# A change to a kernel

A Trainium2 kernel in raw Bass. Each change is traced through the code before it is run; then its result is given, and at the end why.

## The inputs

From the reference program:

~~~python
D_MODEL = 1024
BATCH = 1
SEQ = 512
DEPTH = 1
HEAD_DIM = 64
DIL_GROUPS = ((128, 1), (512, 4), (2048, 16))
N_DIL_GROUPS = 3
A_HEADS_PER_GROUP = 4
A_HEADS = N_DIL_GROUPS * A_HEADS_PER_GROUP
A_WIDTH = A_HEADS * HEAD_DIM
A_OUT = A_HEADS_PER_GROUP * HEAD_DIM
SB_HEADS = 8
SB_WIDTH = SB_HEADS * HEAD_DIM
BLOCK = 128
ROPE_THETA = 10000.0
MEM_LEN = 256
X_HEADS = 4
X_HEAD_DIM = 128
X_WIDTH = X_HEADS * X_HEAD_DIM
D_FF = ((8 * D_MODEL // 3 + 127) // 128) * 128
CONV_WIDTH = 3
EPS = 1e-6
IN_COLS = 3 * A_WIDTH + 3 * SB_WIDTH + 2 * D_MODEL
DEPTH_2 = 2
CHUNK = 64
N_MIXERS = 2
N_A_LAYERS = (DEPTH_2 + 1) // 2
N_B_LAYERS = DEPTH_2 // 2
N_VRES = max(N_B_LAYERS - 1, 0)
PLE_DIM = 256
D_FF_2 = 2816
RMS_EPS = 1e-6
GMLP_BLOCK = 128
GMLP_WIDTH = 2 * D_MODEL
GMLP_GROUPS = 8
GMLP_GROUP_DIM = GMLP_WIDTH // GMLP_GROUPS
LN_EPS = 1e-5
RWKV_HEAD_DIM = 64
RWKV_HEADS = D_MODEL // RWKV_HEAD_DIM
DECAY_LORA = 64
AAA_LORA = 64
MV_LORA = 32
GATE_LORA = 160
GN_EPS = 64e-5
def setup_inputs(seed=0):
    out = dict(first_inputs(seed))
    for name, value in second_inputs(seed + 1).items():
        if name != "x":
            out[name + "_2"] = value
    return out
def setup_inputs(seed=0):
    import zlib
    import numpy as np
    out = dict(_drawn_inputs(seed))
    spreads = {}
    factors = {'ln_mix_g': 3.902,
     'b_gate': 8.0,
     'ln_x_g': 8.0,
     'ln_mem_g': 8.0,
     'conv_b': 18.885,
     'a_b_in_2': 2.805,
     'b_a0_2': 2.688,
     'b_k_k_2': 64.0,
     'ln_ffn_g': 8.0}
    for name, (base, spread) in spreads.items():
        noise = np.random.default_rng([zlib.crc32(name.encode()), seed]).standard_normal(out[name].shape)
        drawn = base * np.exp(spread * noise) if base else spread * noise
        out[name] = __import__('jax').numpy.asarray(drawn.astype(out[name].dtype))
    for name, factor in factors.items():
        out[name] = (out[name] * factor).astype(out[name].dtype)
    return out
~~~

## The kernel

This version passes the check below. Parts that the changes do not touch are left out, as marked.

~~~python
from contextlib import ExitStack
import numpy as np
import concourse.bass as bass
from concourse import mybir
P = 128
T = 512
TB = T // P
D = 1024
KD = D // P
MEM = 256
FF = 2816
KF = FF // P
HALF = KF // 2
SLOT = 2048
HD = 64
# ... lines 16 to 23 left out
EPS, LN_EPS, GN_EPS = 1e-6, 1e-5, 64e-5
# ... lines 25 to 45 left out
VEC = {}
# ... lines 47 to 91 left out
class Steps:
    def __init__(self, sem, total=0):
        self.sem, self.total = sem, total
        self.base = self.per = 0
    def stage(self, per, units):
        self.base, self.per = self.total, per
        self.total += per * units
    def after(self, unit, step):
        return unit * self.per + (self.base + step)
    def before(self, unit, lag, step):
        return unit * self.per + (self.base + step - lag * self.per)
class Named(Steps):
    def __init__(self, sem, names, units, lead=False):
        Steps.__init__(self, sem, len(names) if lead else 0)
        self.names = names
        self.stage(len(names), units)
        self.next = 0
    def one(self, name):
        assert self.names[self.next % self.per] == name, (name, self.names[self.next % self.per])
        self.next += 1
        return 1
    def done(self, unit, name):
        return self.after(unit, self.names.index(name) + 1)
    def before_done(self, unit, name):
        return self.before(unit, 1, self.names.index(name) + 1)
# ... lines 117 to 120 left out
def _build(nc, io, ctx, stop):
# ... lines 122 to 138 left out
    xh = place("xh", [P, KD, T], F32R)
    xl = place("xl", [P, KD, T], F32R)
    vec = place("vec", [P, NVEC])
    const = place("const", [P, NCONST])
    rs = place("rs", [P, T])
    stats = place("stats", [P, 12])
    tmp = place("tmp", [P, 4, T])
# ... lines 146 to 148 left out
    KB = 1024
# ... lines 150 to 155 left out
    ps = ctx.enter_context(nc.psum_tensor("ps", [P, 8, T], F32))
    def table(name):
        return const[:, CONST[name]:CONST[name] + P]
    def col(name, n, count=1):
        return vec[:, VEC[name] + n:VEC[name] + n + count]
    def sem(name):
        return ctx.enter_context(nc.semaphore(name))
# ... lines 163 to 180 left out
    def load(sp, name, k, slot):
        source = io[name][k] if isinstance(k, int) else io[name][bass.ds(k, 1)].rearrange("a p w -> p (a w)")
# ... lines 183 to 199 left out
    def linear(name, kt, cols, xs, act_part=None, dve_part=None, steps=(0, 0), halves=False, token_major=0,
               last_rows=P, norms=None, sums=False):
# ... lines 202 to 218 left out
        with nc.Block(f"linear_{name}", no_gpsimd_drain=True) as block:
            @block.sync
            def _(sp):
                def body(i, u):
                    sp.wait_ge(lo_ready, i + (a + u + 1))
                    load(sp, name, i + (u + 2), (a + u) % 2)
                inside = max(count - 2, 0) // 2 * 2
                paired_loop(sp, inside, body)
                for n in range(a + inside, a + count):
                    if n + 2 < len(order):
                        sp.wait_ge(lo_ready, n + 1)
                        load(sp, *order[n + 2], n % 2)
# ... lines 231 to 258 left out
            def _(act):
                if norms:
                    norms.act(act)
                engine_loop(act, "hi", act_part)
            @block.vector
            def _(dve):
                if norms:
                    norms.dve(dve)
                if sums:
                    nc.vector.memset(rs[:, :], 0.0).then_inc(cleared.sem, 1)
                    dve.wait_ge(cleared.sem, cleared.after(0, 1))
                engine_loop(dve, "lo", dve_part)
            @block.tensor
            def _(pe):
                def multiply(u, half, m, t, fresh):
                    slot = (a + u * per + half) % 2
                    b, o = bank(u, m)
                    hi, lo = xs(t + half * kt)
# ... lines 277 to 322 left out
    x_split = lambda t: (xh[:, t, :], xl[:, t, :])
    class Pass:
        def __init__(self, number, source, gain, split=None, plain=None, onto=False, n_tok=T):
            self.source, self.gain, self.split, self.plain, self.onto, self.n_tok = source, gain, split, plain, onto, n_tok
            self.sums = ps[:, 7 - 5 * number, 0:n_tok // P]
            self.scale = ps[:, 6 - 3 * number, 0:n_tok]
            self.mean, self.root, self.inverse = (stats[:, 4 * n:4 * n + n_tok // P] for n in range(3))
            self.by = "tensor" if number else "before" if summed[0] else "vector"
            summed[0] = False
            self.at = {}
            for s, n in ((n_square, 0 if self.by == "before" else KD), (n_add, KD - 1 if self.by == "vector" else 0),
                         (n_sum, KD if self.by == "tensor" else 1), (n_mean, 1), (n_root, 1), (n_scale, 2), (n_spread, 1),
                         (n_value, KD), (n_onto, KD if onto else 0), (n_high, KD if split else 0),
                         (n_low, KD if split else 0)):
                self.at[s] = s.total
                s.total += n
# ... lines 339 to 374 left out
        def dve(self, dve):
# ... lines 376 to 393 left out
            for t in range(KD):
# ... lines 395 to 399 left out
                else:
                    value = self.scratch(2 + t % 2) if self.split else self.plain[:, t, :]
# ... lines 402 to 407 left out
        def add(self, dve, t):
            self.wait(dve, n_value, t + 1)
            nc.vector.scalar_tensor_tensor(h[:, t, :], self.scratch(2 + t % 2), vec[:, self.gain + t:self.gain + t + 1],
                                           h[:, t, :], ALU.mult, ALU.add).then_inc(n_onto.sem, 1)
        def low(self, dve, t):
            self.wait(dve, n_high, t + 1)
            hi, lo = self.split(t)
            nc.vector.tensor_tensor(lo, self.scratch(2 + t % 2), hi.bitcast(F32), ALU.subtract).then_inc(n_low.sem, 1)
    class Norms:
        def __init__(self, *passes):
            wanted = [dict(source=y, gain=g, onto=True) for y, g in pending] + list(passes)
            del pending[:]
            self.passes = [Pass(n, **p) for n, p in enumerate(wanted)]
        def act(self, act):
            for n, p in enumerate(self.passes):
                p.act(act, self.passes[n - 1] if n else None)
        def pe(self, pe):
            for p in self.passes:
                p.pe(pe)
        def dve(self, dve):
            for p in self.passes:
                p.dve(dve)
        def wait_tile(self, pe, t):
            self.passes[-1].wait_result(pe, t)
        def run(self, name):
            with nc.Block(f"norm_{name}", no_gpsimd_drain=True) as block:
                @block.scalar
                def _(act):
                    self.act(act)
                @block.tensor
                def _(pe):
                    self.pe(pe)
                @block.vector
                def _(dve):
                    self.dve(dve)
    summed = [False]
    pending = []
# ... lines 445 to 462 stand in the diff
            @block.sync
            def _(sp):
                for dst, src in pairs:
                    sp.dma_start(dst, src).then_inc(loaded, 16)
                sp.wait_ge(loaded, loads[0])
    def to_tiles(buf, blocks, scale=None):
        def part(dve, k, products, u):
            for m in range(blocks):
                dst = tile(buf, k * blocks + m)
                last = (nc.vector.tensor_copy(dst, products[m]) if scale is None else
                        nc.vector.tensor_scalar(dst, products[m], scale, None, ALU.mult))
            last.then_inc(psum_read.sem, 1)
        return part
    def onto_h(blocks):
        def part(dve, k, products, u):
            for m in range(blocks):
                dst = tile(h, k * blocks + m)
                last = nc.vector.tensor_tensor(dst, products[m], dst, ALU.add)
            last.then_inc(psum_read.sem, 1)
        return part
    def summing(move, buf, blocks):
        lag = 2 if blocks <= 2 else 1
        def dve_part(dve, k, products, u):
            move(dve, k, products, u)
            for m in range(blocks):
                dve.wait_ge(act_steps.sem, act_steps.after(k, m + 1))
                dve.wait_ge(dve_steps.sem, dve_steps.after(k, m))
                nc.vector.tensor_tensor(rs[:, :], rs[:, :], tmp[:, (u % lag * blocks + m) % 4, :],
                                        ALU.add).then_inc(dve_steps.sem, 1)
        def act_part(act, k, products, u):
            act.wait_ge(psum_read.sem, psum_read.after(k, 1))
            for m in range(blocks):
                act.wait_ge(dve_steps.sem, dve_steps.after(k, m - 3) if m >= 4 else dve_steps.before(k, lag, blocks))
                nc.scalar.activation(tmp[:, (u % lag * blocks + m) % 4, :], tile(buf, k * blocks + m),
                                     ACT.Square).then_inc(act_steps.sem, 1)
        return dict(dve_part=dve_part, act_part=act_part, steps=(blocks, blocks), sums=True)
    def to_tokens(buf, blocks):
        def part(act, k, products, u):
            src = ps[:, 4 * u:4 * u + (blocks + 1) // 2, :].rearrange("p b (t c) -> p (b t) c", c=256)
            dst = buf[:, :, k * 256:(k + 1) * 256] if isinstance(k, int) else buf[:, :, bass.ds(k * 256, 256)]
            nc.scalar.copy(dst, src).then_inc(psum_read.sem, 1)
# ... lines 504 to 507 left out
        def _(sp):
            load(sp, *order[0], 0)
            load(sp, *order[1], 1)
            sp.dma_start(h[:, :, :], io["x"]).then_inc(loaded, 16)
            sp.dma_start(vec[:, :], io["vec"]).then_inc(loaded, 16)
            sp.dma_start(const[:, :], io["const"]).then_inc(loaded, 16)
            sp.wait_ge(loaded, loads[0])
        @block.tensor
        def _(pe):
            pe.sem_inc(chunks_used, 2)
        @block.vector
        def _(dve):
            dve.sem_inc(psum_read.sem, 2)
            dve.sem_inc(dve_steps.sem, 8)
            dve.wait_ge(loaded, loads[0])
            halves = vec[:, VEC["norm"]:VEC["norm"] + 16 * KD].rearrange("p (a n) -> p a n", n=4 * KD)[:, :, KD:2 * KD]
            nc.vector.tensor_scalar(halves, halves, 0.5, None, ALU.mult)
            split_lo(dve, 0, 0, SLOT)
        @block.scalar
        def _(act):
            act.sem_inc(act_steps.sem, 8)
            split_hi(act, 0, 16, 0, SLOT)
    def done(name):
        if stop == name and pending:
            Norms().run("stop")
        return stop == name
# ... lines 534 to 541 left out
    def rotate(first_tile):
        def part(dve, k, products, u):
            one, two = products
# ... lines 545 to 560 left out
    SCALE = HD ** -0.5
# ... lines 562 to 582 left out
    with nc.Block("dilated_attention", no_gpsimd_drain=True) as block:
# ... lines 584 to 626 left out
        def _(dve):
# ... lines 628 to 653 left out
            def low(u):
                j, b = units[u]
                rows, cols = slice(HD * (j % 2), HD * (j % 2) + HD), slice(b * P, (b + 1) * P)
                dve.wait_ge(da_high.sem, da_high.after(u, 1))
                nc.vector.tensor_tensor(ya_l[rows, j // 2, cols], ps[rows, 7, 0:P], ya_h[rows, j // 2, cols].bitcast(F32),
                                        ALU.subtract).then_inc(da_low.sem, 1)
# ... lines 660 to 666 left out
        def _(act):
            def exps(u):
                n = offsets(units[u][1])[3]
                act.wait_ge(da_max.sem, da_max.after(u, 2))
                nc.scalar.activation(masked[:, u % 2, 0:n], masked[:, u % 2, 0:n], ACT.Exp, bias=stat[:, u % 2, 1:2],
                                     scale=SCALE, accum_out=stat[:, u % 2, 2:3]).then_inc(da_exp.sem, 1)
# ... lines 673 to 709 left out
    with nc.Block("stick_breaking", no_gpsimd_drain=True) as block:
# ... lines 711 to 722 left out
            def after(hd):
                pe.wait_ge(sb_cut.sem, sb_cut.after(hd, 4))
                if hd:
                    pe.wait_ge(sb_arg.sem, sb_arg.after(hd - 1, 3))
                for c in range(TB):
                    b, o = BANK[c]
                    for c2 in range(c, TB):
                        n = T - c2 * P
                        last = nc.tensor.matmul(ps[:, 3 + b, o + (c2 - c) * P:o + (c2 - c) * P + n],
                                                table("later" if c2 == c else "ones"), soft[:, SB[c2]:SB[c2] + n],
                                                start=(c2 == c), stop=(c2 == TB - 1), skip_group_check=True)
                last.then_inc(sb_after.sem, 1)
# ... lines 735 to 774 left out
        def _(dve):
            for hd in range(SBH):
# ... lines 777 to 780 left out
                nc.vector.scalar_tensor_tensor(soft[:, :], z[:, :], 0.0, keep[:, :], ALU.max,
                                               ALU.add).then_inc(sb_keep.sem, 1)
# ... lines 783 to 786 left out
                nc.vector.scalar_tensor_tensor(stick[:, :], z[:, :], 0.0, keep[:, :], ALU.min,
                                               ALU.subtract).then_inc(sb_self.sem, 1)
                dve.wait_ge(sb_self.sem, sb_self.after(hd, 1))
                dve.wait_ge(sb_after.sem, sb_after.after(hd, 1))
                for b, o, n in LINES:
                    nc.vector.tensor_tensor(stick[:, o:o + n], stick[:, o:o + n], ps[:, 3 + b, 0:n],
                                            ALU.subtract).then_inc(sb_arg.sem, 1)
                dve.wait_ge(sb_arg.sem, sb_arg.after(hd, 3))
                for c in range(TB):
                    nc.vector.tensor_tensor(stick[:, SB[c]:SB[c] + P], stick[:, SB[c]:SB[c] + P], table("causal"),
                                            ALU.add).then_inc(sb_arg.sem, 1)
                dve.wait_ge(sb_high.sem, sb_high.after(hd, 1))
                nc.vector.tensor_tensor(yb_l[lane(hd), hd // 2, :], ps[lane(hd), 6 + hd % 2, :],
                                        yb_h[lane(hd), hd // 2, :].bitcast(F32), ALU.subtract).then_inc(sb_low.sem, 1)
# ... lines 801 to 803 left out
    mix = area("mix", [P, KD, T], 64 * KB)
    def gate(act, k, products, u):
        for m in range(2):
            last = nc.scalar.activation(tile(gates, k * 2 + m), products[m], ACT.Sigmoid, bias=vcol("b_gate", k * 2 + m))
        last.then_inc(psum_read.sem, 1)
    def gated_a(dve, k, products, u):
        for m in range(KD):
            last = nc.vector.tensor_tensor(mix[:, m, :], products[m], gates[:, m, :], ALU.mult)
        last.then_inc(psum_read.sem, 1)
    def gated_b(dve, k, products, u):
        for m in range(4):
            last = nc.vector.tensor_tensor(tmp[:, m, :], products[m], gates[:, KD + 4 * k + m, :], ALU.mult)
        last.then_inc(psum_read.sem, 1)
        dve.wait_ge(psum_read.sem, psum_read.after(k, 1))
        for m in range(4):
            last = nc.vector.tensor_tensor(mix[:, 4 * k + m, :], mix[:, 4 * k + m, :], tmp[:, m, :], ALU.add)
        last.then_inc(dve_steps.sem, 1)
        dve.wait_ge(dve_steps.sem, dve_steps.after(k, 1))
# ... lines 822 to 829 stand in the diff
    mem_h, mem_l = area("mem_h", [P, KD, MEM], 8 * KB, F32R), area("mem_l", [P, KD, MEM], 16 * KB, F32R)
    xk, xv = area("xk", [P, XH, MEM], 24 * KB), area("xv", [P, 2, XH * P], 28 * KB)
    xq = area("xq", [P, XH, T], 32 * KB)
    xo_h, xo_l = area("xo_h", [P, XH, T], 40 * KB, F32R), area("xo_l", [P, XH, T], 48 * KB, F32R)
# ... lines 834 to 838 left out
    linear("xk", KD, 256, mem_split, dve_part=to_tiles(xk, 2),
           norms=split_norm(VEC["ln_mem"], mem, mem_split, n_tok=MEM))
    linear("xv", KD, 256, mem_split, act_part=to_tokens(xv, 2), token_major=2)
    linear("xq", KD, 256, x_split, dve_part=to_tiles(xq, 2), norms=split_norm(VEC["ln_x"]))
    XSCALE = P ** -0.5
# ... lines 844 to 847 left out
    with nc.Block("cross_attention", no_gpsimd_drain=True) as block:
# ... lines 849 to 899 left out
        def _(act):
            def exps(u):
# ... lines 902 to 904 left out
                nc.scalar.activation(xe[:, u % 2, :], ps[:, u % 2, 0:MEM], ACT.Exp, bias=stat[:, u % 2, 1:2],
                                     scale=XSCALE, accum_out=stat[:, u % 2, 2:3]).then_inc(da_exp.sem, 1)
# ... lines 907 to 932 left out
    def swiglu_dve(dve, k, products, u):
        dve.wait_ge(act_steps.sem, act_steps.after(k, 1))
        dve.wait_ge(dve_steps.sem, dve_steps.before(k, 2, 2))
        nc.vector.tensor_tensor(tmp[:, 2 + u, :], products[1], tmp[:, u, :], ALU.mult).then_inc(dve_steps.sem, 1)
# ... lines 937 to 941 left out
    def conv_dve(dve, k, products, u):
# ... lines 943 to 946 left out
        for side in range(2):
            nc.vector.tensor_scalar(conv[:, side, :], products[side], tap(side, 2), vcol("conv_b", k + side * KF),
                                    ALU.mult, ALU.add).then_inc(dve_steps.sem, 1)
        for back in (1, 2):
            for side in range(2):
                dve.wait_ge(dve_steps.sem, dve_steps.after(k, 2 * back - 1 + side))
                nc.vector.scalar_tensor_tensor(conv[:, side, back:T], products[side][:, 0:T - back], tap(side, 2 - back),
                                               conv[:, side, back:T], ALU.mult, ALU.add).then_inc(dve_steps.sem, 1)
        dve.wait_ge(dve_steps.sem, dve_steps.after(k, 6))
        dve.wait_ge(act_steps.sem, act_steps.after(k, 1))
        nc.vector.tensor_tensor(tmp[:, 2 + u, :], conv[:, 1, :], tmp[:, u, :], ALU.mult).then_inc(dve_steps.sem, 1)
# ... lines 958 to 960 left out
    def conv_act(act, k, products, u):
        act.wait_ge(dve_steps.sem, dve_steps.after(k, 5))
        nc.scalar.activation(tmp[:, u, :], conv[:, 0, :], ACT.Silu).then_inc(act_steps.sem, 1)
        hidden_act(act, k, u, 7)
    linear("up_c", KD, 256, x_split, act_part=conv_act, dve_part=conv_dve, steps=(2, 8),
           norms=split_norm(VEC["ln_ffn"]))
    linear("down_c", HALF, P, hid_split, halves=True, **summing(onto_h(1), h, 1))
    def gain(layer, n):
        return VEC["norm"] + (layer * 8 + n) * KD
    def feed_forward(layer, n, before=()):
        linear(f"up_{layer}{n}", KD, 256, x_split, act_part=swiglu_act, dve_part=swiglu_dve, steps=(2, 2),
               norms=split_norm(gain(layer, 4 * n), before=before))
        linear(f"down_{layer}{n}", HALF, P, hid_split, halves=True, **summing(to_tiles(ybuf, 1), ybuf, 1))
        pending.append((ybuf, gain(layer, 4 * n + 1)))
    pt = area("pt", [P, 2, T], 16 * KB)
    pt_h, pt_l = area("pt_h", [P, 2, T], 20 * KB, F32R), area("pt_l", [P, 2, T], 24 * KB, F32R)
# ... lines 977 to 983 stand in the diff
            last.then_inc(psum_read.sem, 1)
        def proj_part(dve, k, products, u):
            for m in range(KD):
# ... lines 987 to 993 stand in the diff
        v = area("v", [P, TB, GW], 0)
        rows_b, rows_g = area("rows_b", [P, GW], 32 * KB), area("rows_g", [P, GW], 40 * KB)
        s = area("s", [P, KG, T], 48 * KB)
# ... lines 997 to 1002 left out
        def v_dve(dve, k, products, u):
# ... lines 1004 to 1006 left out
            nc.vector.tensor_tensor(tmp[:, 2 * u:2 * u + 2, :].rearrange("p b (t c) -> p (b t) c", c=256), src,
                                    bias.unsqueeze(1).broadcast_to([P, TB, 256]), ALU.add).then_inc(psum_read.sem, 1)
# ... lines 1009 to 1013 left out
        linear("gv", KD, 256, x_split, act_part=v_act, dve_part=v_dve, steps=(1, 0), token_major=TB,
               norms=split_norm(gain(0, 2)))
# ... lines 1016 to 1020 left out
        with nc.Block("gmlp_mix", no_gpsimd_drain=True) as block:
            @block.vector
            def _(dve):
                nc.vector.memset(ws[64:P, :, 0:64], 0.0).then_inc(g_mask.sem, 1)
                for b in range(TB):
                    nc.vector.tensor_reduce(vs[:, b, 0:1], v[:, b, :], AX.X, ALU.add).then_inc(g_mean.sem, 1)
# ... lines 1027 to 1029 left out
                    nc.vector.tensor_scalar(v[:, b, :], v[:, b, :], vs[:, b, 1:2], None,
                                            ALU.subtract).then_inc(g_mean.sem, 1)
                for b in range(TB):
                    dve.wait_ge(g_sq.sem, g_sq.after(b, 1))
                    nc.vector.tensor_scalar(vs[:, b, 3:4], vs[:, b, 2:3], 1.0 / GW, LN_EPS, ALU.mult,
                                            ALU.add).then_inc(g_scale.sem, 1)
                    dve.wait_ge(g_root.sem, g_root.after(b, 1))
                    nc.vector.reciprocal(vs[:, b, 5:6], vs[:, b, 4:5]).then_inc(g_scale.sem, 1)
# ... lines 1038 to 1047 left out
            def _(act):
                for b in range(TB):
                    act.wait_ge(g_mean.sem, g_mean.after(b, 3))
                    if b:
                        act.wait_ge(g_sq.sem, g_sq.after(b - 1, 1))
                    nc.scalar.activation(tmp[:, :, :].rearrange("p a t -> p (a t)"), v[:, b, :], ACT.Square,
                                         accum_out=vs[:, b, 2:3]).then_inc(g_sq.sem, 1)
                for b in range(TB):
                    act.wait_ge(g_scale.sem, g_scale.after(b, 1))
                    nc.scalar.activation(vs[:, b, 4:5], vs[:, b, 3:4], ACT.Sqrt).then_inc(g_root.sem, 1)
            @block.tensor
            def _(pe):
                pe.wait_ge(g_mask.sem, g_mask.after(0, 1))
                pe.wait_ge(g_done.sem, g_done.after(TB - 1, 2))
                for m in range(KG):
                    if m >= 8:
                        pe.wait_ge(g_bias.sem, g_bias.after(m - 8, 1))
                    for b in range(TB):
                        last = nc.tensor.matmul(ps[:, m % 8, b * P:(b + 1) * P], v[:, b, m * P:(m + 1) * P],
                                                ws[:, m // 2, :], start=True, stop=True, skip_group_check=True)
                    last.then_inc(g_mix.sem, 1)
# ... lines 1069 to 1091 left out
    feed_forward(0, 0, before=[dict(source=h, gain=VEC["ln_f"], plain=h)])
# ... lines 1093 to 1102 left out
    def rwkv():
        hn, dx = area("hn", [P, KD, T], 0), area("dx", [P, KD, T], 16 * KB)
        sg, ag = area("sg", [P, KD, T], 0), area("ag", [P, KD, T], 16 * KB)
        r, k, v = (area(name, [P, KD, T], at_ * KB) for name, at_ in (("r", 32), ("k", 48), ("v", 64)))
        lora = area("lora", [P, 4, T], 64 * KB)
        lh, ll = area("lh", [P, 4, T], 80 * KB, F32R), area("ll", [P, 4, T], 72 * KB, F32R)
        gl_h, gl_l = area("gl_h", [P, 2, T], 84 * KB, F32R), area("gl_l", [P, 2, T], 88 * KB, F32R)
        Norms(dict(source=h, gain=gain(1, 2), plain=hn)).run("rwkv")
        x_ready, x_high, x_used = roles("mixed_ready", "mixed_high", "mixed_used")
        with nc.Block("time_shift", no_gpsimd_drain=True) as block:
            @block.vector
            def _(dve):
# ... lines 1115 to 1143 stand in the diff
                    last = nc.scalar.activation(lora[0:n, first_tile + m, :], products[m][0:n], func)
                    last.then_inc(act_steps.sem, 1)
                act.wait_ge(act_steps.sem, act_steps.after(unit, len(rows)))
                act.sem_inc(psum_read.sem, 1)
                for m, n in enumerate(rows):
                    dst = lh[0:n, first_tile + m, :] if len(rows) == 1 else gl_h[0:n, m, :]
                    last = nc.scalar.copy(dst, lora[0:n, first_tile + m, :])
                last.then_inc(act_steps.sem, 1)
            def dve_part(dve, unit, products, u):
                dve.wait_ge(act_steps.sem, act_steps.after(unit, len(rows) + 1))
                for m, n in enumerate(rows):
                    hi = lh[0:n, first_tile + m, :] if len(rows) == 1 else gl_h[0:n, m, :]
# ... lines 1156 to 1179 stand in the diff
            return True
        DECAY = float(np.exp(-0.5))
        x_area = place("x_area", [P, 16, T], offset=x_at)
        other = 1 - first["lora_g2"] % 2
        spare_h = place("spare_h", [P, 4, T], offset=wh_at + other * SLOT * 4)
        spare_l = place("spare_l", [P, 4, T], offset=wl_at + other * SLOT * 4)
        scratch = [x[:, n, :] for x, count in ((x_area, 16), (tmp, 4), (spare_h, 4), (spare_l, 4)) for n in range(count)]
        (e_kk, e_norm, e_sum, e_w, e_wi, e_wx, e_k2, e_rkr, t_a, t_b, t_k, t_r, t_v, ab_t, ab, rb_t, ak_t, rk_t, a_tok,
         b_tok, k_tok, v_tok, x_, xt_, z_, lv_, akv, u0, a_new) = scratch + [rs[:, :]]
# ... lines 1189 to 1191 left out
        ev = Named(sem("operands_vector"), ["kk", "sum", "before", "kscale", "k2", "rkr", "bonus", "cap", "inverse_norm",
                                            "unit_kk", "a", "ka", "b", "k", "r", "r_kept"], KD, lead=True)
        ea = Named(sem("operands_scalar"), ["square", "w", "wi", "wx", "v", "root", "wc"], KD, lead=True)
        et = Named(sem("operands_tensor"), ["norms", "bonuses"], KD, lead=True)
        vs = Named(sem("pair_vector"), ["ab_t", "ab", "x0", "x1", "xt0", "xt1", "lv1", "lv2", "ak_t", "add1", "addt1",
                                        "lv3", "rk_t", "add2", "addt2", "lv4", "add3", "addt3", "lv5", "add4", "addt4",
                                        "rb_t", "add5", "r_new", "m", "n"], KD, lead=True)
        as_ = Named(sem("pair_scalar"), ["b_tok", "a_tok", "z1", "k_tok", "v_tok", "z2", "z3", "akv", "z4", "z5", "u0",
                                         "a_new", "y0"], KD, lead=True)
        tp = Named(sem("pair_tensor"), ["ab_t", "ab", "b_tok", "a_tok", "z1", "ak_t", "rk_t", "dx1", "dxt1", "k_tok", "v_tok",
# ... lines 1202 to 1231 left out
        with nc.Block("rwkv_pairs", no_gpsimd_drain=True) as block:
            @block.vector
            def _(dve):
# ... lines 1235 to 1246 left out
                    mark(nc.vector.tensor_tensor(e_wx, e_sum, tile(sg, m), ALU.subtract), ev, "before")
# ... lines 1248 to 1276 left out
                def pair(m, more):
# ... lines 1278 to 1287 left out
                    def add(n):
# ... lines 1289 to 1395 left out
                    nc.tensor.matmul(ps[:, bank[name], :], table("heads"), x, start=True,
                                     stop=True).then_inc(et.sem, et.one(name))
# ... lines 1398 to 1504 left out
        with nc.Block("rwkv_chain", no_gpsimd_drain=True) as block:
            @block.vector
            def _(dve):
                nc.vector.tensor_copy(state[:, :, :], ag[:, :, 0:C]).then_inc(c_state.sem, 1)
                for c in range(1, NC):
                    at_ = slice(c * C, (c + 1) * C)
                    dve.wait_ge(c_m.sem, c_m.after(c - 1, 1))
                    if c + 1 < NC:
                        nc.vector.tensor_tensor(state[:, :, :], ps[:, 2 + c % 2, :].rearrange("p (m i) -> p m i", m=KD),
                                                wc[:, :, c:c + 1].broadcast_to([P, KD, C]), ALU.mult).then_inc(c_part.sem, 1)
                        dve.wait_ge(c_part.sem, c_part.after(c - 1, 1))
                        nc.vector.tensor_tensor(state[:, :, :], state[:, :, :], ag[:, :, at_],
                                                ALU.add).then_inc(c_state.sem, 1)
                    nc.vector.tensor_tensor(k[:, :, at_], ps[:, c % 2, :].rearrange("p (m t) -> p m t", m=KD), k[:, :, at_],
                                            ALU.add).then_inc(c_read.sem, 1)
            @block.tensor
            def _(pe):
                for c in range(1, NC):
# ... lines 1523 to 1526 left out
                    for m in range(KD):
                        for e in range(2):
                            rows = slice(HD * e, HD * e + HD)
                            nc.tensor.matmul(ps[rows, 2 + c % 2, m * C:(m + 1) * C], sg[rows, m, at_], state[rows, m, :],
                                             start=True, stop=True, skip_group_check=True)
                    for m in range(KD):
                        for e in range(2):
                            rows = slice(HD * e, HD * e + HD)
                            last = nc.tensor.matmul(ps[rows, c % 2, m * C:(m + 1) * C], state[rows, m, :], r[rows, m, at_],
                                                    start=True, stop=True, skip_group_check=True)
                    last.then_inc(c_m.sem, 1)
        c_part.total -= 2
        c_state.total -= 1
        c_y.total -= NC
# ... lines 1541 to 1590 stand in the diff
    if done("rwkv"):
        return finish_with(ctx, nc, io, h[:, :, :], stored)
    feed_forward(1, 1)
    embed(1)
    Norms().run("last")
    finish_with(ctx, nc, io, h[:, :, :], stored)
def finish_with(ctx, nc, io, result, stored):
    with nc.Block("store") as block:
        @block.sync
        def _(sp):
            sp.dma_start(io["out"][:, 0:result.shape[1], :], result).then_inc(stored, 16)
            sp.wait_ge(stored, 16)
# ... lines 1603 to 1619 left out
    for layer in range(2):
# ... lines 1621 to 1642 left out
def kernel(**inputs):
# ... lines 1644 to 1647 left out
    io = {name: nc.dram_tensor(f"in_{name}", a.shape, F32, kind="ExternalInput").ap() for name, a in arrays.items()}
    io["out"] = nc.dram_tensor("result", (P, KD, T), F32, kind="ExternalOutput").ap()
# ... lines 1650 to 1652 left out
~~~

## The check

Each version is built for the chip and then run in the instruction-level simulator with its race detector on. The run must end, and the outputs must be finite and agree with the reference within bounds. A version can fail by a data race, a semaphore race, a deadlock, NaN or inf, wrong values, a read of memory that it has not written, or a refusal by the build. The simulator fills memory that was never written with NaN and refuses most reads of bytes that still belong to an earlier tile. The race detector takes semaphore waits and drains, with what follows from them, as order. Queue order serves between TensorE's matmuls and transposes, except in the row-tile case below; on another engine it does not order a compute instruction's write after an earlier compute instruction's read, whatever the distance. It also counts as data races, when nothing orders them, two engines on one PSUM bank and 32-partition quadrant, reads included; two matmuls from different row tiles of one tiling mode into one bank and quadrant; and two Pool instructions in which different Q7 cores both read or both write the same 16 partitions, the cores being counted from each operand's start partition. A wait on an engine's compute instruction covers its earlier compute instructions. Most reads of SBUF or PSUM bytes last written under another tensor's name are refused, padding included.

## Change 1, to the kernel above

~~~diff
--- before.py
+++ after.py
@@ -445,18 +445,24 @@
     def split_norm(gain, source=None, split=x_split, n_tok=T, before=()):
         return Norms(*before, dict(source=h if source is None else source, gain=gain, split=split, n_tok=n_tok))
     s_high, s_low = roles("split_highs", "split_lows")
-    def split_tiles(source, n, split, name):
-        s_high.stage(n, 1)
-        with nc.Block(f"split_{name}", no_gpsimd_drain=True) as block:
-            @block.scalar
-            def _(act):
-                for t in range(n):
-                    nc.scalar.copy(split(t)[0], source[:, t, :]).then_inc(s_high.sem, 1)
-            @block.vector
-            def _(dve):
-                for t in range(n):
-                    dve.wait_ge(s_high.sem, s_high.after(0, t + 1))
-                    nc.vector.tensor_tensor(split(t)[1], source[:, t, :], split(t)[0].bitcast(F32), ALU.subtract)
+    class Halves:
+        def __init__(self, source, n, split):
+            self.source, self.n, self.split = source, n, split
+            s_high.stage(n, 1)
+            s_low.stage(n, 1)
+            self.base = s_high.base
+        def act(self, act):
+            for t in range(self.n):
+                nc.scalar.copy(self.split(t)[0], self.source[:, t, :]).then_inc(s_high.sem, 1)
+        def pe(self, pe):
+            pass
+        def dve(self, dve):
+            for t in range(self.n):
+                dve.wait_ge(s_high.sem, self.base + t + 1)
+                hi, lo = self.split(t)
+                nc.vector.tensor_tensor(lo, self.source[:, t, :], hi.bitcast(F32), ALU.subtract).then_inc(s_low.sem, 1)
+        def wait_tile(self, pe, t):
+            pe.wait_ge(s_low.sem, self.base + t + 1)
     def fetch(pairs, name):
         loads[0] += 16 * len(pairs)
         with nc.Block(f"fetch_{name}", no_gpsimd_drain=True) as block:
@@ -822,8 +828,7 @@
     linear("gates", KD, 256, x_split, act_part=gate)
     linear("branch_a", 2, D, lambda t: (ya_h[:, t, :], ya_l[:, t, :]), dve_part=gated_a)
     linear("branch_b", 4, 512, lambda t: (yb_h[:, t, :], yb_l[:, t, :]), dve_part=gated_b, steps=(0, 1))
-    split_tiles(mix, KD, x_split, "mix")
-    linear("w_out", KD, 256, x_split, dve_part=onto_h(2))
+    linear("w_out", KD, 256, x_split, norms=Halves(mix, KD, x_split), dve_part=onto_h(2))
     if done("mix"):
         return finish_with(ctx, nc, io, h[:, :, :], stored)
     mem = area("mem", [P, KD, MEM], 0)
@@ -977,7 +982,6 @@
     pgate = area("pgate", [P, KD, T], 0)
     def embed(layer):
         fetch([(pt[:, :, :], io[f"p{layer}"])], f"p{layer}")
-        split_tiles(pt, 2, lambda t: (pt_h[:, t, :], pt_l[:, t, :]), f"p{layer}")
         def gate_part(act, k, products, u):
             for m in range(2):
                 last = nc.scalar.activation(tile(pgate, k * 2 + m), products[m], ACT.Sigmoid)
@@ -987,7 +991,8 @@
                 last = nc.vector.tensor_tensor(ybuf[:, m, :], products[m], pgate[:, m, :], ALU.mult)
             last.then_inc(psum_read.sem, 1)
         linear(f"ple_gate{layer}", KD, 256, x_split, act_part=gate_part, norms=split_norm(gain(layer, 6)))
-        linear(f"ple_proj{layer}", 2, D, lambda t: (pt_h[:, t, :], pt_l[:, t, :]),
+        pt_split = lambda t: (pt_h[:, t, :], pt_l[:, t, :])
+        linear(f"ple_proj{layer}", 2, D, pt_split, norms=Halves(pt, 2, pt_split),
                **summing(proj_part, ybuf, KD))
         pending.append((ybuf, gain(layer, 7)))
     def gmlp():
@@ -1115,29 +1120,34 @@
                 for t in range(KD):
                     nc.vector.tensor_tensor(dx[:, t, 1:T], hn[:, t, 0:T - 1], hn[:, t, 1:T], ALU.subtract)
                     nc.vector.tensor_scalar(dx[:, t, 0:1], hn[:, t, 0:1], -1.0, None, ALU.mult)
-        def mix(n):
-            for s in (x_ready, x_high, x_used):
-                s.stage(KD, 1)
-            with nc.Block(f"mix_{n}", no_gpsimd_drain=True) as block:
-                @block.vector
-                def _(dve):
-                    def low(t):
-                        dve.wait_ge(x_high.sem, x_high.after(0, t + 1))
-                        nc.vector.tensor_tensor(xl[:, t, :], tmp[:, t % 4, :], xh[:, t, :].bitcast(F32),
-                                                ALU.subtract).then_inc(x_used.sem, 1)
-                    for t in range(KD):
-                        if t >= 4:
-                            dve.wait_ge(x_used.sem, x_used.after(0, t - 3))
-                        nc.vector.scalar_tensor_tensor(tmp[:, t % 4, :], dx[:, t, :], col("mu", n * KD + t), hn[:, t, :],
-                                                       ALU.mult, ALU.add).then_inc(x_ready.sem, 1)
-                        if t:
-                            low(t - 1)
-                    low(KD - 1)
-                @block.scalar
-                def _(act):
-                    for t in range(KD):
-                        act.wait_ge(x_ready.sem, x_ready.after(0, t + 1))
-                        nc.scalar.copy(xh[:, t, :], tmp[:, t % 4, :]).then_inc(x_high.sem, 1)
+        class Mix:
+            def __init__(self, n, awaited=True):
+                self.n, self.awaited = n, awaited
+                for s in (x_ready, x_high, x_used):
+                    s.stage(KD, 1)
+                self.base = x_ready.base
+            def act(self, act):
+                for t in range(KD):
+                    act.wait_ge(x_ready.sem, self.base + t + 1)
+                    nc.scalar.copy(xh[:, t, :], tmp[:, t % 4, :]).then_inc(x_high.sem, 1)
+            def pe(self, pe):
+                pass
+            def dve(self, dve):
+                def low(t):
+                    dve.wait_ge(x_high.sem, self.base + t + 1)
+                    nc.vector.tensor_tensor(xl[:, t, :], tmp[:, t % 4, :], xh[:, t, :].bitcast(F32),
+                                            ALU.subtract).then_inc(x_used.sem, 1)
+                for t in range(KD):
+                    if t >= 4:
+                        dve.wait_ge(x_used.sem, self.base + t - 3)
+                    nc.vector.scalar_tensor_tensor(tmp[:, t % 4, :], dx[:, t, :], col("mu", self.n * KD + t), hn[:, t, :],
+                                                   ALU.mult, ALU.add).then_inc(x_ready.sem, 1)
+                    if t:
+                        low(t - 1)
+                low(KD - 1)
+            def wait_tile(self, pe, t):
+                if self.awaited:
+                    pe.wait_ge(x_used.sem, self.base + t + 1)
         def squash(func, first_tile, rows):
             def act_part(act, unit, products, u):
                 for m, n in enumerate(rows):
@@ -1156,24 +1166,18 @@
                     lo = ll[0:n, first_tile + m, :] if len(rows) == 1 else gl_l[0:n, m, :]
                     nc.vector.tensor_tensor(lo, lora[0:n, first_tile + m, :], hi.bitcast(F32), ALU.subtract)
             return {"act_part": act_part, "dve_part": dve_part, "steps": (len(rows) + 1, 0)}
-        mix(3)
-        linear("lora_w", KD, 64, x_split, **squash(ACT.Tanh, 0, (64,)))
-        mix(4)
-        linear("lora_a", KD, 64, x_split, **squash(ACT.Copy, 1, (64,)))
-        mix(5)
-        linear("lora_g", KD, 160, x_split, **squash(ACT.Sigmoid, 2, (P, 32)))
-        mix(0)
-        linear("rr", KD, 256, x_split, dve_part=to_tiles(r, 2))
-        mix(1)
-        linear("rk", KD, 256, x_split, dve_part=to_tiles(k, 2))
-        mix(2)
+        linear("lora_w", KD, 64, x_split, norms=Mix(3), **squash(ACT.Tanh, 0, (64,)))
+        linear("lora_a", KD, 64, x_split, norms=Mix(4), **squash(ACT.Copy, 1, (64,)))
+        linear("lora_g", KD, 160, x_split, norms=Mix(5), **squash(ACT.Sigmoid, 2, (P, 32)))
+        linear("rr", KD, 256, x_split, norms=Mix(0), dve_part=to_tiles(r, 2))
+        linear("rk", KD, 256, x_split, norms=Mix(1), dve_part=to_tiles(k, 2))
         def sigmoid_to(buf, bias):
             def part(act, unit, products, u):
                 for m in range(KD):
                     last = nc.scalar.activation(buf[:, m, :], products[m], ACT.Sigmoid, bias=col(bias, m))
                 last.then_inc(psum_read.sem, 1)
             return part
-        linear("lora_w2", 1, D, lambda t: (lh[:, 0, :], ll[:, 0, :]), act_part=sigmoid_to(sg, "w0"), last_rows=64)
+        linear("lora_w2", 1, D, lambda t: (lh[:, 0, :], ll[:, 0, :]), norms=Mix(2, awaited=False), act_part=sigmoid_to(sg, "w0"), last_rows=64)
         linear("lora_a2", 1, D, lambda t: (lh[:, 1, :], ll[:, 1, :]), act_part=sigmoid_to(ag, "a0"), last_rows=64)
         linear("rv", KD, 256, x_split, dve_part=to_tiles(v, 2))
         if done("rkv"):
@@ -1541,50 +1545,88 @@
         c_m.total -= 1
         c_read.total -= 1
         linear("lora_g2", 2, D, lambda t: (gl_h[:, t, :], gl_l[:, t, :]), dve_part=to_tiles(r, KD), last_rows=32)
-        gn = Named(sem("head_norm_vector"), ["centred", "scale", "inverse", "scaled", "affine", "value", "out", "low"], KD)
-        ga = Named(sem("head_norm_scalar"), ["square", "root", "high"], KD)
-        gt = Named(sem("head_norm_tensor"), ["mean", "var"], KD)
-        with nc.Block("rwkv_output", no_gpsimd_drain=True) as block:
-            @block.tensor
-            def _(pe):
+        class HeadNorms:
+            centre = Named(sem("heads_centred"), ["centred", "scale"], KD)
+            gate = Named(sem("heads_gated"), ["inverse", "scaled", "value", "out", "low"], KD)
+            root = Named(sem("heads_scalar"), ["square", "root"], KD)
+            high = Named(sem("heads_split"), ["high"], KD)
+            sums = Named(sem("heads_sums"), ["mean", "var"], KD)
+            def mean(self, m):
+                return ps[:, 2 + m % 2, :]
+            def var(self, m):
+                return ps[:, 6 + m % 2, :]
+            def y(self, m):
+                return tmp[:, m % 2, :]
+            def spread(self, m):
+                return tmp[:, 2 + m % 2, :]
+            def pe(self, pe):
+                def mean(m):
+                    if m >= 2:
+                        pe.wait_ge(self.centre.sem, self.centre.done(m - 2, "centred"))
+                    nc.tensor.matmul(self.mean(m), table("heads"), k[:, m, :], start=True,
+                                     stop=True).then_inc(self.sums.sem, 1)
+                mean(0)
                 for m in range(KD):
+                    pe.wait_ge(self.root.sem, self.root.done(m, "square"))
                     if m >= 2:
-                        pe.wait_ge(gn.sem, gn.done(m - 2, "scale"))
-                    nc.tensor.matmul(ps[:, m % 2, :], table("heads"), k[:, m, :], start=True, stop=True).then_inc(gt.sem, 1)
-                    pe.wait_ge(ga.sem, ga.done(m, "square"))
-                    nc.tensor.matmul(ps[:, 2 + m % 2, :], table("heads"), tmp[:, 2 + m % 2, :], start=True,
-                                     stop=True).then_inc(gt.sem, 1)
-            @block.scalar
-            def _(act):
+                        pe.wait_ge(self.centre.sem, self.centre.done(m - 2, "scale"))
+                    nc.tensor.matmul(self.var(m), table("heads"), self.spread(m), start=True,
+                                     stop=True).then_inc(self.sums.sem, 1)
+                    if m + 1 < KD:
+                        mean(m + 1)
+            def act(self, act):
+                def square(m):
+                    act.wait_ge(self.centre.sem, self.centre.done(m, "centred"))
+                    if m >= 2:
+                        act.wait_ge(self.gate.sem, self.gate.done(m - 2, "scaled"))
+                    nc.scalar.activation(self.spread(m), self.y(m), ACT.Square).then_inc(self.root.sem, 1)
+                def root(m):
+                    act.wait_ge(self.centre.sem, self.centre.done(m, "scale"))
+                    nc.scalar.activation(self.spread(m), self.spread(m), ACT.Sqrt).then_inc(self.root.sem, 1)
+                square(0)
+                root(0)
                 for m in range(KD):
-                    act.wait_ge(gn.sem, gn.done(m, "centred"))
-                    nc.scalar.activation(tmp[:, 2 + m % 2, :], tmp[:, m % 2, :], ACT.Square).then_inc(ga.sem, 1)
-                    act.wait_ge(gn.sem, gn.done(m, "scale"))
-                    nc.scalar.activation(rs[:, :], rs[:, :], ACT.Sqrt).then_inc(ga.sem, 1)
-                    act.wait_ge(gn.sem, gn.done(m, "out"))
-                    nc.scalar.copy(xh[:, m, :], tmp[:, m % 2, :]).then_inc(ga.sem, 1)
-            @block.vector
-            def _(dve):
+                    if m + 1 < KD:
+                        square(m + 1)
+                    act.wait_ge(self.gate.sem, self.gate.done(m, "out"))
+                    nc.scalar.copy(xh[:, m, :], self.y(m)).then_inc(self.high.sem, 1)
+                    if m + 1 < KD:
+                        root(m + 1)
+            def dve(self, dve):
+                def centred(m):
+                    dve.wait_ge(self.sums.sem, self.sums.done(m, "mean"))
+                    if m >= 2:
+                        dve.wait_ge(self.gate.sem, self.gate.done(m - 2, "low"))
+                    nc.vector.scalar_tensor_tensor(self.y(m), self.mean(m), -1.0 / HD, k[:, m, :], ALU.mult,
+                                                   ALU.add).then_inc(self.centre.sem, 1)
+                def scale(m):
+                    dve.wait_ge(self.sums.sem, self.sums.done(m, "var"))
+                    nc.vector.tensor_scalar(self.spread(m), self.var(m), 1.0 / HD, GN_EPS, ALU.mult,
+                                            ALU.add).then_inc(self.centre.sem, 1)
+                centred(0)
+                scale(0)
                 for m in range(KD):
-                    y = tmp[:, m % 2, :]
-                    def step(ins, name):
-                        ins.then_inc(gn.sem, gn.one(name))
-                        dve.wait_ge(gn.sem, gn.done(m, name))
-                    dve.wait_ge(gt.sem, gt.done(m, "mean"))
-                    step(nc.vector.scalar_tensor_tensor(y, ps[:, m % 2, :], -1.0 / HD, k[:, m, :], ALU.mult, ALU.add),
-                         "centred")
-                    dve.wait_ge(gt.sem, gt.done(m, "var"))
-                    step(nc.vector.tensor_scalar(rs[:, :], ps[:, 2 + m % 2, :], 1.0 / HD, GN_EPS, ALU.mult, ALU.add),
-                         "scale")
-                    dve.wait_ge(ga.sem, ga.done(m, "root"))
-                    step(nc.vector.reciprocal(rs[:, :], rs[:, :]), "inverse")
-                    step(nc.vector.tensor_tensor(y, y, rs[:, :], ALU.mult), "scaled")
-                    step(nc.vector.tensor_scalar(y, y, col("lnx_g", m), col("lnx_b", m), ALU.mult, ALU.add), "affine")
-                    step(nc.vector.tensor_tensor(y, y, v[:, m, :], ALU.add), "value")
-                    step(nc.vector.tensor_tensor(y, y, r[:, m, :], ALU.mult), "out")
-                    dve.wait_ge(ga.sem, ga.done(m, "high"))
-                    step(nc.vector.tensor_tensor(xl[:, m, :], y, xh[:, m, :].bitcast(F32), ALU.subtract), "low")
-        linear("rout", KD, 256, x_split, **summing(to_tiles(sg, 2), sg, 2))
+                    y = self.y(m)
+                    dve.wait_ge(self.root.sem, self.root.done(m, "root"))
+                    nc.vector.reciprocal(self.spread(m), self.spread(m)).then_inc(self.gate.sem, 1)
+                    if m + 1 < KD:
+                        centred(m + 1)
+                    dve.wait_ge(self.gate.sem, self.gate.done(m, "inverse"))
+                    nc.vector.scalar_tensor_tensor(y, y, col("lnx_g", m), self.spread(m), ALU.mult,
+                                                   ALU.mult).then_inc(self.gate.sem, 1)
+                    dve.wait_ge(self.gate.sem, self.gate.done(m, "scaled"))
+                    nc.vector.scalar_tensor_tensor(y, y, col("lnx_b", m), v[:, m, :], ALU.add,
+                                                   ALU.add).then_inc(self.gate.sem, 1)
+                    dve.wait_ge(self.gate.sem, self.gate.done(m, "value"))
+                    nc.vector.tensor_tensor(y, y, r[:, m, :], ALU.mult).then_inc(self.gate.sem, 1)
+                    if m + 1 < KD:
+                        scale(m + 1)
+                    dve.wait_ge(self.high.sem, self.high.done(m, "high"))
+                    nc.vector.tensor_tensor(xl[:, m, :], y, xh[:, m, :].bitcast(F32),
+                                            ALU.subtract).then_inc(self.gate.sem, 1)
+            def wait_tile(self, pe, t):
+                pe.wait_ge(self.gate.sem, self.gate.done(t, "low"))
+        linear("rout", KD, 256, x_split, norms=HeadNorms(), **summing(to_tiles(sg, 2), sg, 2))
         pending.append((sg, gain(1, 3)))
     if rwkv():
         return finish_with(ctx, nc, io, h[:, :, :], stored)
~~~

### Trace

1. Hunks in order.
 - Hunk 1: `split_tiles` (own block) becomes class `Halves`, run inside a linear. It touches `s_high`, `s_low`, source, hi and lo tiles.
 - Hunk 2: `w_out` gets `norms=Halves(mix, KD, x_split)`; xh, xl.
 - Hunks 3 and 4: the pt split moves from before `ple_gate` into `ple_proj`; pt, pt_h, pt_l.
 - Hunk 5: `mix(n)` becomes class `Mix`; tmp, xh, xl, hn, dx, `x_ready`, `x_high`, `x_used`.
 - Hunk 6: six `mix` calls become `norms=Mix(..)`, and Mix(2) moves inside `lora_w2` with `awaited=False`.
 - Hunk 7: `rwkv_output` becomes `HeadNorms` inside `rout`; tmp halves, PSUM banks 2, 3, 6, 7, five semaphores, k, v, r, xh, xl; rs is no longer used.

2. Halves counts. Does one base serve two semaphores? `self.base = s_high.base`, and the PE waits `s_low` at `self.base + t + 1`. Every printed stage moves both by n: mix gives base 0 to 8, pt layer 0 gives 8 to 10, pt layer 1 gives 10 to 12. For pt layer 1, ACT raises s_high to 11 and 12; DVE waits 11, 12; s_low reaches 11, 12; the PE waits 11, 12. The old code never incremented `s_low` in a printed line. A use of `s_high` alone in left-out lines would break the equality, but none is printed. The base is stored at construction, so later stages do not move it.

3. Halves data. ACT writes hi, DVE waits for it and writes lo, and the PE waits for lo, which follows hi. The sources `mix` and `pt` come from earlier blocks; the block boundary already ordered these before. lo is written once per tile. Operands are SBUF only, with `hi.bitcast(F32)` as before. This closes.

4. The later pt split: does anything overwrite pt between fetch and use? pt lies at 16 to 20 KB of the area, pgate at 0 with KD*T*4 = 16 KB, ending at 16 KB exactly. `ple_gate` writes pgate and the norm's h, xh, xl, tmp. ybuf is still pending when pt is fetched, so the two already coexisted. pt_h at 20 to 24 KB and pt_l at 24 to 28 KB are now written in `ple_proj` before their reads. In `ple_proj`, DVE runs `norms.dve`, then the rs memset, then its loop; Halves uses neither rs nor tmp, so `summing` meets no new neighbour there.

5. Mix. All three semaphores are staged by KD together, so bases agree: 0, 8, 16, 24, 32, 40 in call order. Trip t=0: DVE writes tmp[0], x_ready base+1; ACT copies to xh, x_high base+1. Trip t=1: tmp[1], then low(0) waits x_high base+1 and raises x_used to base+1. Trip t=4: waits x_used base+1, that is low(0), before rewriting tmp[0]; ACT's read of tmp[0] preceded low(0). Trip t=7: waits base+4, low(3), issued at t=4. The last low(7) waits base+8. No wait points ahead of its producer. The PE waits x_used base+t+1, which implies xh and xl.

6. Mix(2) in `lora_w2` overlaps with the sigmoid output. sg is `area("sg", .., 0)` and hn is `area("hn", .., 0)`: the same bytes. Does ACT write sg while DVE still reads hn? ACT runs `norms.act(act)` before `engine_loop(act, "hi", act_part)`, and its last Mix trip waits `x_ready` base+8, incremented by the last DVE instruction that reads hn and dx. A wait on an engine's compute instruction covers its earlier compute instructions. So every sg write follows every hn read. ag (over dx) is written in the next block. The remaining DVE lows touch only tmp, xh, xl. The PE reads lh and ll here, not xh, so skipping the wait is right; `rv` reads xh and xl two blocks later. Closed.

7. Does Mix disturb the other linears it joins? `squash` writes lora, lh, ll, gl_h, gl_l at 64 KB and up; r and k are at 32 and 48 KB; hn and dx fill 0 to 32 KB. Neither squash nor `to_tiles` uses tmp. No conflict.

8. HeadNorms counts. centre has 2 per unit, in issue order centred(0), scale(0), centred(1), scale(1) and so on: done values 2m+1 and 2m+2. gate has 5: inverse, scaled, value, out, low at 5m+1 to 5m+5; the interleaved centred and scale go to the other semaphore. root alternates square, root; sums alternates mean, var; high is one per tile. All match.

9. HeadNorms progress.
 - PE mean(0) → DVE centred(0) → ACT square(0) → PE var(0) → DVE scale(0) → ACT root(0).
 - Trip 0: DVE reciprocal(0), then centred(1) needs mean(1), which the PE issues right after var(0). ACT's square(1) precedes its wait for out(0). DVE goes on to out(0), then scale(1) needs var(1), which needs square(1): available. ACT high(0), DVE low(0), ACT root(1).
 - Trip 1: centred(2) needs low(0), done, and mean(2), which needs centred(0), done. square(2) needs scaled(0); var(2) needs scale(0).
 - Trip 7: no successor; out(7), high(7), low(7). No cycle.

10. HeadNorms SBUF hazards. y(m) is tmp[m%2]: centred(m) waits low(m-2), which follows high(m-2) and out(m-2). scaled(m) reads y(m) from the same engine; the root(m) wait follows scale(m), var(m), square(m), centred(m), so the write has completed and ACT's read is over. spread(m) is tmp[2+m%2]: square(m) waits scaled(m-2), its last reader. scale(m) overwrites it after the var(m) matmul that read it. root, then reciprocal, then the `inverse` wait order the in-place chain. low waits high, which waited out. The Trainium skill warns that the DRAIN does not make a same-engine read-after-write safe; here each such pair has a wait.

11. HeadNorms PSUM. mean in banks 2 and 3, var in 6 and 7. mean(m) waits centred(m-2), and var(m) waits scale(m-2), each the last DVE reader of that bank. Could `rout` use these banks? The body of `bank(u, m)` is left out, but `to_tokens` reads from `4 * u`, and Pass uses 7, 6, 2, 3 inside linears of the same 256 width, which fits products at 0, 1, 4, 5. The Trainium skill's PSUM page requires two engines' accesses that nothing orders to be separated by bank or quadrant; that holds with this layout. Each DVE operation has at most one PSUM input.

12. After HeadNorms, `summing` lets ACT write tmp. It waits `psum_read.after(k, 1)`, incremented by a DVE move issued after low(7), so all DVE tmp readers are covered; ACT's own high(7) read precedes low(7). The rs memset now has no HeadNorms rival. sg at 0 to 16 KB is apart from r, k, v at 32 KB and above.

13. Values. y·g·inverse, then + b + v, then ·r: the same algebra as the old steps. xh and xl had been written as `x_area`, but HeadNorms rewrites each tile under its own name before the PE reads it. In Python, class-body `sem`, `Named`, `KD` resolve from enclosing scopes; method names and attributes (`mean`, `var`, `root`, `gate`) do not clash.

14. Where the PE calls `norms.pe` and `wait_tile` is left out. The new classes supply the `act`, `pe`, `dve` and `wait_tile` of the printed `Norms`. One-unit linears with norms (`lora_w`, `ple_proj`) are new in the printed code, which leaves some risk.

15. Forecast: a pass. The riskiest new access is sg written over hn in `lora_w2`, closed by `act.wait_ge(x_ready.sem, self.base + t + 1)` running before the engine loop. The residual risks are a lone stage of `s_high` and the left-out PE loop.

Verdict before the run: it passes the check (chance of passing: 83 in 100).

### Result

The version passed the check.

## Why change 1 passed

A near version read memory that it had not written, or went out of bounds:

~~~text
RuntimeError: Attempt to read data for sbuf tensor dx_62_11384 (id: 67) accessed memory that's potentially conflicting with
  - ag_64_11386 (line 132, 
~~~

From that version to this one:

~~~diff
--- before.py
+++ after.py
@@ -1122,6 +1122,6 @@
                     nc.vector.tensor_scalar(dx[:, t, 0:1], hn[:, t, 0:1], -1.0, None, ALU.mult)
         class Mix:
-            def __init__(self, n):
-                self.n = n
+            def __init__(self, n, awaited=True):
+                self.n, self.awaited = n, awaited
                 for s in (x_ready, x_high, x_used):
                     s.stage(KD, 1)
@@ -1147,5 +1147,6 @@
                 low(KD - 1)
             def wait_tile(self, pe, t):
-                pe.wait_ge(x_used.sem, self.base + t + 1)
+                if self.awaited:
+                    pe.wait_ge(x_used.sem, self.base + t + 1)
         def squash(func, first_tile, rows):
             def act_part(act, unit, products, u):
@@ -1177,7 +1178,7 @@
                 last.then_inc(psum_read.sem, 1)
             return part
-        linear("lora_w2", 1, D, lambda t: (lh[:, 0, :], ll[:, 0, :]), act_part=sigmoid_to(sg, "w0"), last_rows=64)
+        linear("lora_w2", 1, D, lambda t: (lh[:, 0, :], ll[:, 0, :]), norms=Mix(2, awaited=False), act_part=sigmoid_to(sg, "w0"), last_rows=64)
         linear("lora_a2", 1, D, lambda t: (lh[:, 1, :], ll[:, 1, :]), act_part=sigmoid_to(ag, "a0"), last_rows=64)
-        linear("rv", KD, 256, x_split, norms=Mix(2), dve_part=to_tiles(v, 2))
+        linear("rv", KD, 256, x_split, dve_part=to_tiles(v, 2))
         if done("rkv"):
             return True
~~~

The riskiest line is `norms=Mix(2, awaited=False)` on `lora_w2`, because `area` lays names over the same bytes: hn and sg both at 0, dx and ag both at 16 * KB. Mix(2) is the last reader of hn and dx; `lora_w2` writes sg and `lora_a2` writes ag.

Inside `lora_w2`, ACT runs `norms.act(act)` before `engine_loop`. Its last trip waits `x_ready` at base + 8, raised by the last DVE instruction that reads hn and dx, so every sg write follows every hn read. Block order puts the ag writes of `lora_a2` after `lora_w2`. The PE multiplies lh and ll there and needs no wait on xh or xl, which `rv` reads two linears later.

The near version hung `norms=Mix(2)` on `rv`, after both sigmoid linears. Its `scalar_tensor_tensor` then read dx bytes that `lora_a2` had written as ag, and hn bytes that `lora_w2` had written as sg. The message names the dx and ag pair. The deciding rule is in the check and the message: most reads of SBUF or PSUM bytes last written under another tensor's name are refused, and this one was. In the kernel before the change, `mix(2)` ran before `lora_w2`, which protected the same reads.

The trace in hindsight. The forecast was right. Step 6 decided it: it found sg over hn and ag over dx, and closed both with the `x_ready` wait at base + 8 and the later block for ag. Step 11 guessed the product banks, since the body of `bank` is left out; step 13 took x_area to share bytes with xh and xl, though `x_at` is not printed; step 14 left the callers of `pe` and `wait_tile` open. The simulator's pass settles these doubts for this check, as it does the lone stage of `s_high`. A run on a chip: not run.

To carry over. When a step moves from its own block into a later linear, list every name laid over the bytes it reads and confirm that its last read is ordered before the first write under the other name.
